# A change to a kernel

A Trainium2 kernel in raw Bass. Each change is traced through the code before it is run; then its result is given, and at the end why.

## The inputs

From the reference program:

~~~python
D_MODEL = 1024
BATCH = 1
SEQ = 512
DEPTH = 2
DEC_BATCH = 8
DEC_SEQ = 8
PAST_LEN = 256
PAGE_SIZE = 128
EPS = 1e-6
DN_HEADS = 4
DN_HEAD_DIM = 128
DN_WIDTH = DN_HEADS * DN_HEAD_DIM
CONV_WIDTH = 4
DN_CHUNK = 64
SWA_GROUPS = ((128, 1), (512, 4), (2048, 16))
N_SWA_GROUPS = len(SWA_GROUPS)
SWA_HEADS = 4
SWA_HEAD_DIM = 64
SWA_WIDTH = N_SWA_GROUPS * SWA_HEADS * SWA_HEAD_DIM
SWA_OUT = SWA_HEADS * SWA_HEAD_DIM
SWA_BLOCK = 128
ROPE_THETA = 10000.0
POOL_WINDOWS = (2, 4, 8, 16)
N_POOL_GROUPS = len(POOL_WINDOWS)
POOL_GROUP = 384
POOL_WIDTH = N_POOL_GROUPS * POOL_GROUP
POOL_BUF = max(POOL_WINDOWS) - 1
N_BRANCH = 3
IN_SIZES = (3 * DN_WIDTH, DN_WIDTH, DN_HEADS, DN_HEADS, 3 * SWA_WIDTH, POOL_WIDTH, N_BRANCH * D_MODEL)
IN_COLS = sum(IN_SIZES)
PEER_KEYS = 128
PEER_EXPERTS = PEER_KEYS * PEER_KEYS
PEER_HEADS = 8
PEER_TOPK = 16
PEER_DKEY = 256
PEER_BLOCK = 128
kernel_name = "hybrid_deltanet_dilated_pool_peer_step"
~~~

The reference program's inputs, by name, type and shape:

~~~text
x_prompt: float32 [1, 512, 1024]
x_sample: float32 [8, 8, 1024]
state_delta: float32 [2, 8, 4, 128, 128]
state_conv: float32 [2, 8, 3, 1536]
cache_win0: float32 [2, 8, 128, 2, 4, 64]
cache_win1: float32 [2, 8, 256, 2, 4, 64]
cache_win2: float32 [2, 8, 256, 2, 4, 64]
state_pool: float32 [2, 8, 15, 1536]
norm_mix: float32 [2, 1024]
w_in: float32 [2, 1024, 8968]
conv_w: float32 [2, 4, 1536]
a_log: float32 [2, 4]
dt_bias: float32 [2, 4]
dn_norm: float32 [2, 128]
w_pool: float32 [2, 4, 384, 384]
pool_scale: float32 [2, 1536]
w_branch: float32 [2, 2304, 1024]
w_out: float32 [2, 1024, 1024]
norm_ffn: float32 [2, 1024]
peer_query: float32 [2, 1024, 2048]
peer_subkeys: float32 [2, 2, 128, 128]
peer_up: float32 [2, 16384, 1024]
peer_down: float32 [2, 16384, 1024]
norm_final: float32 [1024]
~~~

## The kernel

This version passes the check below. Parts that the changes do not touch are left out, as marked.

~~~python
import itertools
import math
import numpy as np
from contextlib import ExitStack
import concourse.bass as bass
from concourse import mybir
F32 = mybir.dt.float32
U32 = mybir.dt.uint32
ALU = mybir.AluOpType
ACT = mybir.ActivationFunctionType
AX = mybir.AxisListType
D = 1024
DEPTH = 2
SEQ, NB, NT = 512, 8, 8
PAST = 256
EPS = 1e-6
H, HD = 4, 128
# ... lines 18 to 20 left out
SLOTS, SD = 4, 64
SW = len(GROUPS) * SLOTS * SD
# ... lines 23 to 30 left out
KEYS, PH, TOPK = 128, 8, 16
EXPERTS = KEYS * KEYS
NQ = PH * 2
P = 128
TILES = 5
KT = D // P
NS = NB * NT
TOK = SEQ + NS
HALF = TOK // 2
# ... lines 40 to 45 left out
def cols(n):
    return slice(n * P, n * P + ROWS[n])
# ... lines 48 to 57 left out
def constants():
# ... lines 59 to 74 left out
    seg = [(k >= q), (k <= q)]
    for _, dil in GROUPS[1:]:
# ... lines 77 to 79 left out
    t, quad = i[:, None] % NT, i[:, None] // 32
    seg = [np.arange(128)[None] >= t]
    for _, dil in GROUPS[1:]:
        seg.append((PAST + t - np.arange(PAST)[None]) % dil == 0)
    k = np.arange(32)[None]
    for _, dil in GROUPS:
# ... lines 86 to 93 left out
    put("count", np.tile(np.stack(cnt)[None], (P, 1, 1)))
# ... lines 95 to 113 left out
        self.pe_a = make("pe_a")
        self.pe_b = make("pe_b")
        self.pe_c = make("pe_c")
        self.pe_d = make("pe_d")
        self.pe_e = make("pe_e")
        self.act_a = make("act_a")
        self.act_b = make("act_b")
# ... lines 121 to 123 left out
        self.dve_a = make("dve_a")
        self.dve_b = make("dve_b")
        self.dve_c = make("dve_c")
# ... lines 127 to 188 left out
AT_MIX, AT_LATE, AT_WORK = 0, 8192, 16384
AT_OC = AT_WORK + 16384
class Room:
    def __init__(self, nc, at, end):
        self.nc, self.at, self.end = nc, at, end
    def __call__(self, name, shape, dt=F32):
        at = self.at
# ... lines 196 to 215 left out
def ident(g, rows=P):
    return table(g, "ident", rows)[:, 0:rows]
# ... lines 218 to 222 left out
    g.turn = 1 - g.turn
    g.s = g.sets[g.turn]
def clear_other_set(pool, g):
    for first, last in g.runs[1 - g.turn]:
        pool.sem_clear(range(first, last + 1))
def clear_single(pool, runs):
    for first, last in runs:
# ... lines 230 to 301 left out
        last = nc.tensor.matmul(part_b(g, u), weights(k), rhs(k)[:, HALF:TOK], start=k == 0, stop=k == nk - 1)
# ... lines 303 to 503 left out
def delta_chunks(nc, g, t, o, l, zT, cc, vecs, ab, heads, gb, sb, slab):
# ... lines 505 to 510 left out
    qT = lambda n, h: cc[:, h, cols(n)]
# ... lines 512 to 517 left out
    bank = lambda b, r, w: g.ps[0:r, b, 0:H * w].rearrange("p (h c) -> p h c", h=H)
    depth = [LEVELS, LEVELS, LEVELS, LEVELS, 3]
    steps = [[(n, k - 1 - n) for n in reversed(range(TILES)) if 0 <= k - 1 - n < depth[n]] for k in range(TILES + LEVELS)]
    units = [unit for step in steps for unit in step]
# ... lines 522 to 527 left out
    turn = lambda unit: units.index(unit) % 2 if units.index(unit) >= wide else 0
# ... lines 529 to 535 left out
    with nc.Block() as block:
        @block.tensor
        def _(pe):
# ... lines 539 to 568 left out
            def update(n, j):
# ... lines 570 to 588 left out
                if j > 0:
# ... lines 590 to 594 left out
                    last.then_inc(s.pe_b, 1)
# ... lines 596 to 619 left out
        def _(act):
            link = Link(act, s.link_act)
            act.wait_ge(s.dve_b, 1)
            link(nc.scalar.activation(ab[:, :, 0:4], ab[:, :, 0:4], ACT.Exp, scale=-1.0))
            link(nc.scalar.activation(heads[:, 0:4], heads[:, 0:4], ACT.Exp))
            nc.scalar.activation(gb[:, :, 4:8], ab[:, :, 4:8], ACT.Exp, scale=-1.0).then_inc(s.act_b, 1)
            nc.scalar.activation(ab[:, :, 0:4], ab[:, :, 0:4], ACT.Ln, bias=1.0).then_inc(s.act_b, 1)
            for u in range(2 * TILES):
                n, v = u // 2, u % 2
                act.wait_ge(s.pe_e, u + 1)
                nc.scalar.copy((vrow if v else krow)[0:ROWS[n], n, :], g.ps[0:ROWS[n], u % 2, :]).then_inc(s.act_e, 1)
            for k, step in enumerate(steps):
                if k < TILES:
# ... lines 633 to 636 left out
                    if n >= 2:
                        act.wait_ge(s.dve_c, n - 1)
                    nc.scalar.activation(egr[:, (n % 2) * 512:(n % 2) * 512 + H * r].rearrange("p (h c) -> p h c", h=H),
                                         bank(2, P, r), ACT.Exp).then_inc(s.act_c, 1)
                for n, j in step:
                    if j:
                        act.wait_ge(s.pe_a, mixed((n, j)))
                        if j > 1:
                            act.wait_ge(s.pe_b, mixed((n, j - 1)))
                        nc.scalar.copy(heads_of(mid, n), bank(mid_bank((n, j)), ROWS[n], ROWS[n])).then_inc(s.act_a, 1)
        @block.vector
        def _(dve):
# ... lines 649 to 654 left out
            nc.vector.tensor_tensor(a, a, cl[:, :, 0:4], ALU.max).then_inc(s.dve_b, 1)
            dve.wait_ge(s.act_b, 2)
# ... lines 657 to 670 left out
            def products(n):
                r = ROWS[n]
                dve.wait_ge(s.act_d, 2 * n + 2)
                dve.wait_ge(s.pe_d, n + 1)
                link(nc.vector.tensor_tensor(heads_of(low, n), heads_of(dec, n), bank(3, r, r), ALU.mult))
                link(nc.vector.tensor_tensor(heads_of(low, n), heads_of(low, n), bank(5, r, r), ALU.mult))
                nc.vector.tensor_tensor(heads_of(dec, n), heads_of(dec, n), bank(6, r, r), ALU.mult).then_inc(s.banks_read, 1)
# ... lines 678 to 686 left out
                nc.vector.tensor_tensor(cc[:, 0:H, cols(n)], cc[:, 0:H, cols(n)], e, ALU.mult).then_inc(s.dve_c, 1)
            def update(n, j):
                r = ROWS[n]
                if j < LEVELS - 1:
# ... lines 691 to 693 left out
                    nc.vector.tensor_tensor(heads_of(inv, n), bc(ident(g, r), 1, H) if j == 0 else heads_of(inv, n),
                                            bank(inv_bank((n, j)), r, r), ALU.subtract).then_inc(s.inv_done, 1)
                if j > 0:
                    dve.wait_ge(s.pe_b, mixed((n, j)))
                    nc.vector.tensor_tensor(heads_of(invT, n), heads_of(invT, n), bank(invT_bank((n, j)), r, r), ALU.subtract
                                            ).then_inc(s.dve_a, 1)
# ... lines 700 to 706 left out
        def _(pool):
# ... lines 708 to 714 left out
            def scale_rows(n):
                r = ROWS[n]
                pool.wait_ge(s.dve_c, n + 1)
# ... lines 718 to 722 left out
            for k, step in enumerate(steps):
                for n, j in step:
# ... lines 725 to 729 left out
                    else:
                        pool.wait_ge(s.pe_a, mixed((n, j - 1)))
# ... lines 732 to 756 left out
    with nc.Block() as block:
        @block.sync
        def _(sp):
# ... lines 760 to 762 left out
            sp.wait_ge(s.dve_b, 4)
            sp.dma_start(layer(o["delta_p"], l)[0].rearrange("h d e -> d h e"), state[:, 0]).then_inc(s.delta_stored, 16)
            for h in range(H):
                sp.wait_ge(s.dve_c, 2 * h + 2)
                sp.dma_start(sd_out[:, h].rearrange("b d e -> d b e"), st[:, h]).then_inc(s.delta_stored, 16)
        @block.tensor
        def _(pe):
            def carried(n):
                pe.wait_ge(s.dve_b, n)
# ... lines 772 to 788 left out
            def outputs(n):
# ... lines 790 to 798 left out
                last.then_inc(s.pe_d, 1)
# ... lines 800 to 808 left out
            def sample_rows(of):
# ... lines 810 to 814 left out
                last.then_inc(s.pe_b, 1)
# ... lines 816 to 820 left out
            def sample_queries():
                pe.wait_ge(s.act_b, 2)
                sample_rows(lambda h: cc[:, h, SEQ:TOK])
            def sample_values():
# ... lines 825 to 829 left out
                last.then_inc(s.pe_b, 1)
            def sample_outputs():
                pe.wait_ge(s.act_b, 5)
# ... lines 833 to 838 left out
                last.then_inc(s.pe_b, 1)
# ... lines 840 to 843 left out
            def sample_states(u):
# ... lines 845 to 847 left out
                if u >= 2:
                    pe.wait_ge(s.dve_c, u - 1)
                nc.tensor.matmul(g.ps[:, 5 + half, :], krow[own, 4, h * HD:(h + 1) * HD], spread_new[own, h].rearrange("p b e -> p (b e)"),
                                 start=True, stop=True).then_inc(s.pe_a, 1)
# ... lines 852 to 891 left out
        def _(pool):
# ... lines 893 to 902 left out
            pool.wait_ge(s.pe_b, 2)
            decayed(0)
            decayed(1)
            pool.wait_ge(s.act_b, 5)
# ... lines 907 to 914 left out
        def _(act):
# ... lines 916 to 920 left out
            def squares(n):
                act.wait_ge(s.pe_d, n + 1)
# ... lines 923 to 934 left out
            act.wait_ge(s.pe_b, 1)
            for half in range(2):
                nc.scalar.copy(carried_rows[:, half], g.ps[:, sample_bank[half], :]).then_inc(s.act_b, 1)
            squares(1)
            roots(1)
            act.wait_ge(s.pe_b, 2)
            for half in range(2):
                nc.scalar.copy(query_rows[:, half], g.ps[:, sample_bank[half], :]).then_inc(s.act_b, 1)
            act.wait_ge(s.pe_b, 3)
            nc.scalar.copy(sample_new, bank(6, NS, HD)).then_inc(s.act_b, 1)
            squares(2)
            roots(2)
            act.wait_ge(s.pe_b, 4)
# ... lines 948 to 953 left out
        def _(dve):
            link = Link(dve, s.link_dve)
            def new_values(n):
                dve.wait_ge(s.x_sum, n)
                dve.wait_ge(s.u_copied, n + 1)
                if n >= 3:
                    dve.wait_ge(s.pe_d, n - 1)
                nc.vector.tensor_tensor(vnew[:, n % 2], u_rows[:, n], bank(2, P, HD), ALU.add).then_inc(s.dve_d, 1)
            def next_state(n):
                dve.wait_ge(s.pe_c, n + 1)
                if n:
                    dve.wait_ge(s.pe_d, n)
                to = state[:, (n + 1) % 2]
                if n == 0:
                    nc.vector.tensor_copy(to, bank(4, P, HD)).then_inc(s.dve_b, 1)
# ... lines 969 to 975 left out
                last.then_inc(s.dve_b, 1)
# ... lines 977 to 990 left out
            def sample_state(u):
# ... lines 992 to 994 left out
                dve.wait_ge(s.pe_a, u + 1)
                nc.vector.tensor_tensor(part, part, g.ps[:, 5 + half, :].rearrange("p (b e) -> p b e", b=4), ALU.add).then_inc(s.dve_c, 1)
            for n in range(4):
                dve.wait_ge(s.u_sum, n + 1)
                nc.vector.tensor_copy(u_rows[:, n], bank(6 + n % 2, P, HD)).then_inc(s.u_copied, 1)
# ... lines 1000 to 1015 left out
            nc.vector.tensor_tensor(g.oa[:, :, cols(4)], bank(7, P, NS), z_of(4), ALU.mult).then_inc(s.link_dve, 1)
# ... lines 1017 to 1038 left out
class Gates:
# ... lines 1040 to 1053 left out
    def project(self, pe, v, bank=7, behind=0):
        nc, g, s = self.nc, self.g, self.g.s
        i, at = v // 2, v % 2 * HALF
# ... lines 1057 to 1060 left out
        for k in range(KT):
            last = nc.tensor.matmul(g.ps[:, bank, 0:HALF], self.ring[:, i % GATE_RING, k, :], g.hT[:, k, at:at + HALF],
                                    start=k == 0, stop=k == KT - 1)
        last.then_inc(s.gate_sum, 1)
    def copy(self, act, v, bank=7):
        g, s = self.g, self.g.s
        i, at = v // 2, v % 2 * HALF
        if v % 2 == 0 and (self.l or i >= GATE_OUT):
            act.wait_ge(s.gate_stored[i % GATE_OUT], 16 * (self.l * (GATE_UNITS // GATE_OUT) + i // GATE_OUT))
        act.wait_ge(s.gate_sum, self.l * 2 * GATE_UNITS + v + 1)
        self.nc.scalar.copy(self.out[:, i % GATE_OUT, at:at + HALF], g.ps[:, bank, 0:HALF]).then_inc(s.gate_copied, 1)
AT_VALUES, AT_SLAB = AT_LATE + 1536, AT_LATE + 4608
# ... lines 1073 to 1076 left out
def window_stage(nc, g, t, o, l, slots, slab):
    late, sb = g.space(AT_LATE), g.space(AT_WORK)
    vals_s, qkT_s = late("vals_s", [P, SW]), late("qkT_s", [P, 12, NS])
    vals = g.space(AT_VALUES)("vals", [P, 4, SW])
    gates = Gates(nc, g, t, l, sb)
    turned = sb.above()
    qkT = sb("qkT", [P, 12, SEQ])
    window_in(nc, g, t, o, l, slab, vals, vals_s, qkT, qkT_s, gates, sb.above())
# ... lines 1085 to 1087 left out
    window_prompt(nc, g, o, l, vals, vals_s, qkT, gates, caches, g.space(AT_PROMPT))
    next_semaphores(g)
    window_samples(nc, g, t, l, vals_s, qkT_s, gates, caches, turned, g.space(AT_VALUES), places, slots)
# ... lines 1091 to 1093 left out
def store_rows(eng, o, l, kv, rows, done):
    heads2 = lambda ap: ap.rearrange("b t v h d -> b t v (h d)")
    count = 0
    for i in range(3):
        for n in range(3 if i == 0 else 0, 4):
            at = n * P if i else 0
            eng.dma_start(heads2(layer(o[f"win{i}_p"], l))[0, at:at + P, kv], rows(n, i)).then_inc(done, 16)
            count += 16
        keep = min(GROUPS[i][0], PAST + NT)
        eng.dma_start(heads2(layer(o[f"win{i}_s"], l))[:, keep - NT:keep, kv], rows(4, i)).then_inc(done, 16)
        count += 16
    assert count == VALUE_STORES
def window_in(nc, g, t, o, l, slab, vals, vals_s, qkT, qkT_s, gates, sb):
# ... lines 1107 to 1113 left out
    value = lambda n: vals[:, n] if n < 4 else vals_s[0:NS]
    turned = lambda n: qkT[:, :, cols(n)] if n < 4 else qkT_s
    with nc.Block() as block:
        @block.sync
        def _(sp):
# ... lines 1119 to 1122 left out
            sp.wait_ge(s.dve_a, 2 * TILES)
            store_rows(sp, o, l, 0, lambda n, i: qk[0:ROWS[n], n, SW + i * 256:SW + (i + 1) * 256], s.keys_stored)
        @block.gpsimd
        def _(pool):
            clear_other_set(pool, g)
            pool.wait_ge(s.delta_stored, DELTA_STORES * (l + 1))
            for n in range(TILES):
                r = ROWS[n]
                pool.wait_ge(s.act_b, 3 * TILES + n + 1)
                if n >= 2:
                    pool.wait_ge(s.dve_a, 2 * (n - 1))
                nc.gpsimd.tensor_tensor(work(n, 2), half(n, 1), trig("sin", n), ALU.mult).then_inc(s.pool_a, 1)
                nc.gpsimd.tensor_tensor(work(n, 3), half(n, 1), trig("cos", n), ALU.mult).then_inc(s.pool_a, 1)
            for i in range(GATE_RING):
                gates.load(pool, i)
# ... lines 1138 to 1140 left out
        def _(pe):
            for i in range(6):
# ... lines 1143 to 1147 left out
                for n in range(TILES):
                    u = i * TILES + n
                    if u >= 4:
                        pe.wait_ge(s.act_b, u - 3)
                    for k in range(KT):
                        if n < 4:
                            last = nc.tensor.matmul(g.ps[0:P, u % 4, 0:WB], g.hT[:, k, cols(n)], w[:, k, :],
                                                    start=k == 0, stop=k == KT - 1)
                        else:
                            for a in range(2):
                                last = nc.tensor.matmul(g.ps[a * NS:(a + 1) * NS, u % 4, 0:WB // 2], g.hT[:, k, cols(n)],
                                                        w[:, k, a * (WB // 2):(a + 1) * (WB // 2)], start=k == 0, stop=k == KT - 1)
                    last.then_inc(s.pe_a, 1)
                    if i == 5:
                        pe.wait_ge(s.dve_a, 2 * n + 2)
                        for j in range(3):
# ... lines 1164 to 1166 left out
                            for c in range(4):
                                k = 4 * j + c
                                last = nc.tensor.transpose(g.ps[:, 4 + v % 4, c * P:c * P + ROWS[n]], qk[0:ROWS[n], n, k * P:(k + 1) * P],
                                                           ident(g, ROWS[n]))
                            last.then_inc(s.pe_b, 1)
                if i < 5:
                    pe.wait_ge(s.pe_a, (i + 1) * TILES)
                    pe.sem_inc(s.slab_free, 1)
        @block.scalar
        def _(act):
            for i in range(6):
                for n in range(TILES):
                    u, r = i * TILES + n, ROWS[n]
                    act.wait_ge(s.pe_a, u + 1)
                    dst = qk[0:r, n, i * WB:(i + 1) * WB] if i < 4 else value(n)[:, (i - 4) * WB:(i - 3) * WB]
                    if n < 4:
                        nc.scalar.copy(dst, g.ps[0:r, u % 4, 0:WB]).then_inc(s.act_b, 1)
                    else:
                        nc.scalar.copy(dst[:, 0:WB // 2], g.ps[0:NS, u % 4, 0:WB // 2]).then_inc(s.link_act, 1)
                        nc.scalar.copy(dst[:, WB // 2:WB], g.ps[NS:P, u % 4, 0:WB // 2]).then_inc(s.act_b, 1)
                    if i == 5 and n == 0:
                        act.wait_ge(s.delta_stored, DELTA_STORES * (l + 1))
                    for j in range(3 if i == 5 else 0):
                        v = 3 * n + j
                        act.wait_ge(s.pe_b, v + 1)
                        nc.scalar.copy(turned(n)[:, 4 * j:4 * j + 4, :],
                                       g.ps[:, 4 + v % 4, :].rearrange("p (k c) -> p k c", k=4)[:, :, 0:ROWS[n]]).then_inc(s.act_c, 1)
        @block.vector
        def _(dve):
            link = Link(dve, s.link_dve)
            dve.wait_ge(s.delta_stored, DELTA_STORES * (l + 1))
            for n in range(TILES):
                dve.wait_ge(s.act_b, 3 * TILES + n + 1)
                link(nc.vector.tensor_tensor(work(n, 0), half(n, 0), trig("cos", n), ALU.mult))
                link(nc.vector.tensor_tensor(work(n, 1), half(n, 0), trig("sin", n), ALU.mult))
                dve.wait_ge(s.pool_a, 2 * n + 2)
                nc.vector.tensor_tensor(half(n, 0), work(n, 0), work(n, 2), ALU.subtract).then_inc(s.dve_a, 1)
                nc.vector.tensor_tensor(half(n, 1), work(n, 1), work(n, 3), ALU.add).then_inc(s.dve_a, 1)
SEG = (0, 256, 768, 1280)
LEN_S = (128, 256, 256)
def window_prompt(nc, g, o, l, vals, vals_s, qkT, gates, caches, sb):
    s = g.s
    sc, pT = sb("sc", [P, 2, 1280]), sb("pT", [P, 2, 10, P])
    stat = sb("stat", [P, 2, 4])
    units = [(n, h) for n in range(4) for h in range(SLOTS)]
    qT = lambda n, i, h: qkT[(h % 2) * SD:(h % 2 + 1) * SD, 2 * i + h // 2, cols(n)]
    kTt = lambda m0, m1, i, h: qkT[(h % 2) * SD:(h % 2 + 1) * SD, 6 + 2 * i + h // 2, m0 * P:m1 * P]
    def segments(n):
        out, at = [], 0
        for i in range(3):
            m0 = max(0, n - 1) if i == 0 else 0
            w = (n + 1 - m0) * P
            out.append((i, m0, n + 1 - m0, at, SEG[i + 1] - w))
            at += w
# ... lines 1221 to 1226 stand in the diff
        def _(sp):
            store_rows(sp, o, l, 1, lambda n, i: (vals[:, n] if n < 4 else vals_s[0:NS])[:, i * 256:(i + 1) * 256], s.values_stored)
            sp.wait_ge(s.keys_stored, (l + 1) * VALUE_STORES)
            caches.ahead(sp)
        @block.gpsimd
        def _(pool):
            clear_other_set(pool, g)
            clear_single(pool, g.mixing_runs)
            for i in range(len(units)):
                gates.store(pool, i)
            pool.wait_ge(s.values_stored, (l + 1) * VALUE_STORES)
# ... lines 1238 to 1282 stand in the diff
        def _(act):
            quad = 0
            def exps(u):
                n, h = units[u]
                w = segments(n)[1]
                act.wait_ge(s.dve_d, u + 1)
                nc.scalar.activation(sc[:, u % 2, 0:w], sc[:, u % 2, 0:w], ACT.Exp, bias=stat[:, u % 2, 1:2], scale=SD ** -0.5,
                                     accum_out=stat[:, u % 2, 2:3]).then_inc(s.act_a, 1)
            exps(0)
            for u in range(len(units)):
# ... lines 1293 to 1320 stand in the diff
                dve.wait_ge(s.dve_a, u + 1)
                link(nc.vector.reduce_max(stat[:, u % 2, 0:1], sc[:, u % 2, 0:w], AX.X))
                nc.vector.tensor_scalar(stat[:, u % 2, 1:2], stat[:, u % 2, 0:1], -SD ** -0.5, None, ALU.mult).then_inc(s.dve_d, 1)
# ... lines 1324 to 1330 stand in the diff
                if u + 1 < len(units):
                    first(u + 1)
                dve.wait_ge(s.act_a, u + 1)
                link(nc.vector.reciprocal(stat[:, u % 2, 3:4], stat[:, u % 2, 2:3]))
                nc.vector.tensor_scalar(sc[:, u % 2, 0:w], sc[:, u % 2, 0:w], stat[:, u % 2, 3:4], None, ALU.mult).then_inc(s.dve_b, 1)
                if u % 2 == 0 and u:
                    last(u // 2 - 1)
            last(len(units) // 2 - 1)
QUAD = 4
KEY_RING = 3
S_CACHED, S_OWN = 5 * P, QUAD * NT
S_WIDTH = S_CACHED + 3 * S_OWN
S_UNITS = [(half, pair) for half in range(2) for pair in range(2)]
CACHE_TILES = [(0, 0), (1, 0), (1, 1), (2, 0), (2, 1)]
def cache_rows(t, l, i):
    return layer(t[f"cache_win{i}"], l).rearrange("b t v h d -> b t v (h d)")
class Caches:
    def __init__(self, g, t, l, sb):
        self.g, self.t, self.l = g, t, l
        self.keys = sb("kc", [P, KEY_RING, 5, 256])
        self.values = [sb("vc", [P, QUAD, 5, 256]), sb("vc", [P, QUAD, 5, 256])]
    def load_keys(self, sp, b, sem):
        for i, (j0, j1) in enumerate(((0, 1), (1, 3), (3, 5))):
            sp.dma_start(self.keys[:, b % KEY_RING, j0:j1],
                         cache_rows(self.t, self.l, i)[b, 0:(j1 - j0) * P, 0].rearrange("(m p) c -> p m c", p=P)).then_inc(sem, 16)
    def load_values(self, sp, half, sem):
        for j, (i, m) in enumerate(CACHE_TILES):
            sp.dma_start(self.values[half][:, :, j], cache_rows(self.t, self.l, i)[half * QUAD:(half + 1) * QUAD, m * P:(m + 1) * P, 1]
                         .rearrange("b p c -> p b c")).then_inc(sem, 16)
    def ahead(self, sp):
        for b in range(KEY_RING):
            self.load_keys(sp, b, self.g.s.loaded2)
        self.load_values(sp, 0, self.g.s.loaded2)
        sp.wait_ge(self.g.s.loaded2, 48 * KEY_RING + 80)
def window_samples(nc, g, t, l, vals_s, qkT_s, gates, caches, turned, low, high, slots):
    s = g.s
    kTc = turned("kTc", [P, 10 * QUAD, P])
    apart = low("apart", [P, 6, NB, QUAD, NT])
    pT = high("pT", [P, 2, 8, P])
    sc, stat = [low("sc", [P, S_WIDTH]), high("sc", [P, S_WIDTH])], low("stat", [P, 2, 4])
    key_rows = (s.slab0, s.slab1, s.map0)
    mask = table(g, "smask")
# ... lines 1373 to 1376 left out
    with nc.Block() as block:
        @block.gpsimd
        def _(pool):
            clear_other_set(pool, g)
            for i in range(first_gate // 2, GATE_UNITS):
                gates.store(pool, i)
        @block.sync
        def _(sp):
            for b in range(KEY_RING, NB):
                sp.wait_ge(s.pe_a, (10 * (b - KEY_RING) + 9) // 4 + 1)
# ... lines 1387 to 1391 left out
        def _(pe):
            def keys(q):
                if q >= 2:
                    pe.wait_ge((s.act_a, s.dve_a)[q % 2], (q - 2) // 2 + 1)
                for e in range(4 * q, 4 * q + 4):
# ... lines 1397 to 1399 left out
                    last = nc.tensor.transpose(g.ps[:, q % 2, (e % 4) * P:(e % 4 + 1) * P],
                                               caches.keys[:, b % KEY_RING, j, pair * P:(pair + 1) * P], ident(g))
                last.then_inc(s.pe_a, 1)
            def gate(i):
                gates.project(pe, first_gate + i, gate_bank(i), 1 if gate_bank(i - 1) != gate_bank(i) and i > 9 else 0)
            def scores(u):
                half, pair = S_UNITS[u]
                bank = score_bank(u)
                if pair == 0:
                    pe.wait_ge(s.act_a, 5 * (half + 1))
                    pe.wait_ge(s.dve_a, 5 * (half + 1))
                if u == 0:
                    pe.wait_ge(s.copied, 2)
                if u >= 2:
                    pe.wait_ge(s.act_c, u - 1)
                    pe.wait_ge(s.dve_c, u - 1)
                for j, (i, m) in enumerate(CACHE_TILES):
                    for c in range(QUAD):
                        to = g.ps[32 * c:32 * c + 32, bank + j // 4, (j % 4) * P:(j % 4 + 1) * P]
                        nc.tensor.matmul(to, apart[:, 2 * i + pair, half * QUAD + c].rearrange("p a t -> p (a t)"),
                                         kTc[:, 10 * c + 2 * j + pair, :], start=True, stop=True)
                for i in range(3):
                    for c in range(QUAD):
                        to = g.ps[32 * c:32 * c + 32, bank + 1, P + i * S_OWN:P + (i + 1) * S_OWN]
                        last = nc.tensor.matmul(to, apart[:, 2 * i + pair, half * QUAD + c].rearrange("p a t -> p (a t)"),
                                                qkT_s[:, 6 + 2 * i + pair, half * S_OWN:(half + 1) * S_OWN], start=True, stop=True)
                last.then_inc(s.pe_b, 1)
            def turn(u):
                half = S_UNITS[u][0]
                bank, own = score_bank(u), slice(half * S_OWN, (half + 1) * S_OWN)
                pe.wait_ge(s.dve_d, u + 1)
                for j in range(5):
                    nc.tensor.transpose(g.ps[:, bank + j // 4, (j % 4) * P:(j % 4 + 1) * P], sc[u % 2][:, j * P:(j + 1) * P], ident(g))
                for i in range(3):
                    last = nc.tensor.matmul(g.ps[own, bank + 1, (1 + i) * P:(2 + i) * P],
                                            sc[u % 2][:, S_CACHED + i * S_OWN:S_CACHED + (i + 1) * S_OWN], ident(g), start=True, stop=True)
                last.then_inc(s.pe_d, 1)
            def values(u):
                half, pair = S_UNITS[u]
                own = slice(half * S_OWN, (half + 1) * S_OWN)
                pe.wait_ge(s.act_c, u + 1)
                pe.wait_ge(s.dve_c, u + 1)
# ... lines 1442 to 1445 left out
                for i in range(3):
                    nc.tensor.matmul(g.ps[:, 2, 0:P], vals_s[own, i * 256 + pair * P:i * 256 + (pair + 1) * P], pT[own, u % 2, 5 + i, :],
                                     start=i == 0, stop=False)
                for c in range(QUAD):
                    for j in range(5):
                        last = nc.tensor.matmul(g.ps[:, 2, 32 * c:32 * c + 32], caches.values[half][:, c, j, pair * P:(pair + 1) * P],
                                                pT[:, u % 2, j, 32 * c:32 * c + 32], start=False, stop=j == 4 and c == QUAD - 1)
# ... lines 1453 to 1459 left out
            scores(0)
            scores(1)
# ... lines 1462 to 1465 left out
            turn(0)
# ... lines 1467 to 1472 left out
            turn(1)
# ... lines 1474 to 1478 left out
            scores(2)
            scores(3)
            gate(7)
            gate(8)
            turn(2)
            gate(9)
            values(2)
            turn(3)
# ... lines 1487 to 1491 left out
        def _(act):
            def keys(q):
                act.wait_ge(s.pe_a, q + 1)
                if q == 10:
                    act.wait_ge(s.pe_b, 2)
                nc.scalar.copy(key_group(q), g.ps[:, 0, :].rearrange("p (k c) -> p k c", k=4)).then_inc(s.act_a, 1)
            def gate(i):
                gates.copy(act, first_gate + i, gate_bank(i))
            def exps(u):
                act.wait_ge(s.dve_e, u + 1)
                nc.scalar.activation(sc[u % 2][:], sc[u % 2][:], ACT.Exp, bias=stat[:, u % 2, 1:2], scale=SD ** -0.5,
                                     accum_out=stat[:, u % 2, 2:3]).then_inc(s.act_b, 1)
            def turned(u):
                act.wait_ge(s.pe_d, u + 1)
                if u >= 2:
                    act.wait_ge(s.pe_e, u - 1)
                nc.scalar.copy(pT[:, u % 2, 0:4], g.ps[:, score_bank(u), :].rearrange("p (k c) -> p k c", k=4)).then_inc(s.act_c, 1)
# ... lines 1509 to 1537 left out
        def _(dve):
            link = Link(dve, s.link_dve)
            def keys(q):
                dve.wait_ge(s.pe_a, q + 1)
                if q == 11:
                    dve.wait_ge(s.pe_b, 2)
                nc.vector.tensor_copy(key_group(q), g.ps[:, 1, :].rearrange("p (k c) -> p k c", k=4)).then_inc(s.dve_a, 1)
            def first(u):
                bank = score_bank(u)
                dve.wait_ge(s.pe_b, u + 1)
                if u >= 2:
                    dve.wait_ge(s.pe_d, u - 1)
                nc.vector.tensor_tensor(sc[u % 2][:, 0:512], g.ps[:, bank, :], mask[:, 0:512], ALU.add).then_inc(s.dve_b, 1)
                nc.vector.tensor_tensor(sc[u % 2][:, 512:S_WIDTH], g.ps[:, bank + 1, 0:S_WIDTH - 512], mask[:, 512:S_WIDTH], ALU.add
                                        ).then_inc(s.dve_b, 1)
                dve.wait_ge(s.dve_b, 2 * u + 2)
                link(nc.vector.reduce_max(stat[:, u % 2, 0:1], sc[u % 2][:], AX.X))
                nc.vector.tensor_scalar(stat[:, u % 2, 1:2], stat[:, u % 2, 0:1], -SD ** -0.5, None, ALU.mult).then_inc(s.dve_e, 1)
            def normalise(u):
                dve.wait_ge(s.act_b, u + 1)
                link(nc.vector.reciprocal(stat[:, u % 2, 3:4], stat[:, u % 2, 2:3]))
                nc.vector.tensor_scalar(sc[u % 2][:], sc[u % 2][:], stat[:, u % 2, 3:4], None, ALU.mult).then_inc(s.dve_d, 1)
            def turned(u):
                half, bank = S_UNITS[u][0], score_bank(u) + 1
                own = slice(half * S_OWN, (half + 1) * S_OWN)
                dve.wait_ge(s.pe_d, u + 1)
                if u >= 2:
                    dve.wait_ge(s.pe_e, u - 1)
                nc.vector.tensor_copy(pT[:, u % 2, 4], g.ps[:, bank, 0:P]).then_inc(s.link_dve, 1)
                link.n += 1
                nc.vector.tensor_copy(pT[own, u % 2, 5:8], g.ps[own, bank, P:4 * P].rearrange("p (k c) -> p k c", k=3)).then_inc(s.dve_c, 1)
                dve.wait_ge(s.link_dve, link.n)
            def out(u):
                half, pair = S_UNITS[u]
                at = SEQ + half * S_OWN
# ... lines 1573 to 1622 left out
def pool_stage(nc, g, t, o, l, oc, slots, merge):
# ... lines 1624 to 1639 left out
    with nc.Block() as block:
        @block.sync
        def _(sp):
# ... lines 1643 to 1649 left out
            sp.wait_ge(s.pe_d, 6)
# ... lines 1651 to 1655 left out
            sp.wait_ge(s.pe_d, 12)
# ... lines 1657 to 1666 left out
        def _(pool):
# ... lines 1668 to 1673 left out
            for k in range(G):
                i = k % 2
                pool.wait_ge(s.dve_a, 6 * k + 6)
# ... lines 1677 to 1682 left out
        def _(pe):
            def old_rows(k):
# ... lines 1685 to 1687 left out
                elif k == 1:
                    pe.wait_ge(s.dve_b, 1)
# ... lines 1690 to 1694 left out
                last.then_inc(s.pe_b, 1)
            def tails(k):
                pe.wait_ge(s.pool_a, 2 * k + 2)
                pe.wait_ge(s.dve_b, min(k + 2, G))
# ... lines 1699 to 1701 left out
            def maps(k):
                pe.wait_ge(maps_in[k % 2], 16 * (k // 2 + 1))
                pe.wait_ge(s.dve_c, 3 * k + 3)
                for c in range(3):
                    for a in range(2):
# ... lines 1707 to 1712 left out
                        last.then_inc(s.pe_d, 1)
            def raw(p):
# ... lines 1715 to 1720 left out
                if p >= 2:
                    pe.wait_ge(s.act_a, p - 1)
                    pe.wait_ge(s.dve_a, 2 * (p - 1))
# ... lines 1724 to 1727 left out
                last.then_inc(s.pe_a, 1)
                if p % 4 == 3:
                    pe.wait_ge(s.pe_a, p + 1)
# ... lines 1731 to 1746 left out
        def _(act):
            def raw(p):
                k, c = p // 3, unit(p)[1]
                if k >= 2:
                    act.wait_ge(s.dve_c, 3 * (k - 1))
                    act.wait_ge(s.pool_a, 2 * (k - 1))
                act.wait_ge(s.pe_a, p + 1)
                nc.scalar.copy(ext[:, k % 2, c, PBUF:PBUF + HALF], bank_a(p)).then_inc(s.act_a, 1)
            def rows(k):
                gi = group(k)
                act.wait_ge(s.pe_c, k + 1)
                nc.scalar.copy(new[:, gi * PG:(gi + 1) * PG], g.ps[0:PBUF + NS, 7, 0:PG]).then_inc(s.act_c, 1)
            def scale(k):
                for c in range(3):
                    u = 3 * group(k) + c
                    for a in range(2):
                        m = 6 * k + 2 * c + a
                        act.wait_ge(s.pe_d, m + 1)
# ... lines 1765 to 1777 left out
        def _(dve):
            link = Link(dve, s.link_dve)
            o_c, _ = CONST["count"]
            def old_rows(k):
                dve.wait_ge(s.pe_b, k + 1)
                if k >= 2:
                    dve.wait_ge(s.pool_a, 2 * (k - 1))
                nc.vector.tensor_copy(ext[:, k % 2, :, UP:UW].rearrange("p c (b j) -> p c b j", b=NB)[:, :, :, 0:PBUF],
                                      g.ps[:, 7, 0:360].rearrange("p (c b j) -> p c b j", c=3, b=NB)).then_inc(s.dve_b, 1)
            def raw(p):
                k, c = p // 3, unit(p)[1]
                dve.wait_ge(s.pe_a, p + 1)
                nc.vector.tensor_copy(ext[:, k % 2, c, PBUF + HALF:UP], bank_b(p)[:, 0:SEQ - HALF]).then_inc(s.dve_a, 1)
                nc.vector.tensor_copy(smp(k % 2, c)[:, :, PBUF:], bank_b(p)[:, SEQ - HALF:HALF].rearrange("p (b j) -> p b j", b=NB)
                                      ).then_inc(s.dve_a, 1)
            def means(p):
# ... lines 1794 to 1796 left out
                dve.wait_ge(s.dve_a, 2 * p + 2)
                dve.wait_ge(s.dve_b, k + 1)
# ... lines 1799 to 1803 left out
                if k >= 2:
                    dve.wait_ge(s.pe_d, 6 * (k - 1))
# ... lines 1806 to 1813 left out
                nc.vector.tensor_tensor(d[:, 0:16], d[:, 0:16], e[:, PBUF:PBUF + 16], ALU.subtract).then_inc(s.dve_c, 1)
# ... lines 1815 to 1842 left out
class Output:
# ... lines 1844 to 1852 left out
        self.units = len(self.columns)
    def place(self, n):
        return self.ORDER.index(n)
    def added(self, n):
        return 2 * (self.place(n) + 1)
    def bank(self, n, i):
# ... lines 1859 to 1867 left out
    def turn(self, pe, n):
        nc, g, s, v, r = self.nc, self.g, self.g.s, self.place(n), ROWS[n]
        pe.wait_ge(s.normed, v + 1)
        if v >= 2:
            pe.wait_ge(s.hT_a, v - 1)
            pe.wait_ge(s.hT_b, v - 1)
        for k in range(KT):
            last = nc.tensor.transpose(g.ps[:, 2 * (v % 2) + k // 4, (k % 4) * P:(k % 4) * P + r], self.rows[0:r, n, k * P:(k + 1) * P], ident(g, r))
        last.then_inc(s.turned, 1)
# ... lines 1877 to 1932 left out
    def vector(self, dve, link):
# ... lines 1934 to 1946 left out
        for v, n in enumerate(self.ORDER):
            r, root = ROWS[n], self.ss[0:ROWS[n], n:n + 1]
            for i in range(2):
                part = g.x[0:r, n, i * 512:(i + 1) * 512]
                dve.wait_ge(s.out_sum, 2 * v + (2 if n == 4 else i + 1))
                at = i * NS if n == 4 else 0
                nc.vector.tensor_tensor(part, part, g.ps[at:at + r, self.bank(n, i), :], ALU.add).then_inc(s.x_added, 1)
# ... lines 1954 to 1964 left out
class Late:
    def __init__(self, room):
        self.places = room[:].rearrange("p (i d) -> p i d", i=LATE)
        parts, at = [], 0
# ... lines 1969 to 1977 left out
        self.nc, self.g, self.sc, self.sc0, self.ids, self.gates = nc, g, sc, sc0, ids, gates
        self.top, self.at = sb("top", [P, 2, TOPK]), sb("at", [P, 2, TOPK], U32)
# ... lines 1980 to 2034 left out
CHOICES = PH * TOPK
# ... lines 2036 to 2043 left out
EARLY, LATE = 8, 4
# ... lines 2045 to 2051 left out
PLACE = [place_of(q) for q in range(PAIRS)]
# ... lines 2053 to 2055 left out
def score_expert_stage(nc, g, t, l, rows, sc, sc0, ids, gates, router, late, w_q, out, sb):
# ... lines 2057 to 2059 left out
    early, qT = g.space(AT_WORK)("early", [P, EARLY, 2 * D]), sb("qT", [P, 2, TOK])
    dot, gel, weight = (sb(name, [P, 2, GROUP]) for name in ("dot", "gel", "weight"))
    diag = sb("diag", [P, DIAGS, P])
    place = lambda q: early[:, PLACE[q]] if PLACE[q] < EARLY else late.places[:, PLACE[q] - EARLY]
# ... lines 2064 to 2078 left out
    with nc.Block() as block:
# ... lines 2080 to 2144 left out
        def _(act):
# ... lines 2146 to 2154 left out
            def scores(u):
                act.wait_ge(s.pe_b, u + 1)
                if u >= 2:
                    if u >= 4:
                        act.wait_ge(s.routed, TOGETHER * (u // 2 - 2) + 1)
                    nc.scalar.copy(sc0[:, u // 2 % 2, u % 2, :], g.ps[:, 6, 0:P]).then_inc(s.scored0, 1)
                nc.scalar.copy(sc[:, 0:3, u, :], g.ps[:, 6, P:].rearrange("p (n k) -> p n k", n=3)).then_inc(s.scored, 1)
                nc.scalar.copy(sc[0:NS, 3, u, :], g.ps[0:NS, 7, 0:P]).then_inc(s.scored, 1)
# ... lines 2163 to 2210 left out
        def _(pe):
# ... lines 2212 to 2224 left out
            def scores(u):
                pe.wait_ge(s.act_a, asked(u))
                if u:
                    pe.wait_ge(s.scored, 2 * u)
                pe.wait_ge(s.scored0, max(u, 2))
                for n in range(1 if u < 2 else 0, TILES):
                    last = nc.tensor.matmul(g.ps[0:ROWS[n], 6 + n // 4, (n % 4) * P:(n % 4 + 1) * P], qT[:, u % 2, cols(n)],
                                            late.keysT[:, u % 2, :], start=True, stop=True)
                last.then_inc(s.pe_b, 1)
# ... lines 2234 to 2285 left out
def build(nc, t, o):
    with ExitStack() as ctx:
        g = State()
        sb = lambda name, shape, dt=F32: ctx.enter_context(nc.sbuf_tensor(fresh(name), shape, dt))
# ... lines 2290 to 2306 left out
        (keep, _), (mixing, of_mixing), (experts, of_experts) = common(), common(), common()
# ... lines 2308 to 2315 left out
        g.sets, g.runs, g.turn = [made for made, _ in pairs], [runs for _, runs in pairs], 0
# ... lines 2317 to 2321 left out
        g.before = sb("before", [P, 1])
# ... lines 2323 to 2325 left out
        g.ps = ctx.enter_context(nc.psum_tensor("ps", [P, 8, 512], F32))
# ... lines 2327 to 2339 left out
        for l in range(DEPTH):
# ... lines 2341 to 2351 left out
            rows, ids, gates = ffn("rows", [P, TILES, D]), ffn("ids", [P, TILES, CHOICES], U32), ffn("gates", [P, TILES, CHOICES])
            sc, sc0 = g.space(AT_MIX)("sc", [P, TILES - 1, NQ, KEYS]), ffn("sc", [P, 2, 2, KEYS])
# ... lines 2354 to 2393 left out
~~~

## The check

Each version is built for the chip and then run in the instruction-level simulator with its race detector on. The run must end, and the outputs must be finite and agree with the reference within bounds. A version can fail by a data race, a semaphore race, a deadlock, NaN or inf, wrong values, a read of memory that it has not written, or a refusal by the build. The simulator fills memory that was never written with NaN and refuses most reads of bytes that still belong to an earlier tile.

## Change 1, to the kernel above

~~~diff
--- before.py
+++ after.py
@@ -1221,6 +1221,8 @@
         return out, at
     tiles_of = lambda n: [(i, m0 + j) for i, m0, m, _, _ in segments(n)[0] for j in range(m)]
     quads = list(itertools.accumulate(-(-len(tiles_of(n)) // 4) for n, _ in units))
+    place = lambda a, i: (4, a * 256) if i == 0 else (2 * a + i - 1, 0)
+    quad_bank, value_bank = 5, 6
     mask = table(g, "amask")
     with nc.Block() as block:
         @block.sync
@@ -1238,45 +1240,54 @@
         @block.tensor
         def _(pe):
             quad = [0]
-            def scores(u):
-                n, h = units[u]
-                if u >= 1:
-                    pe.wait_ge(s.dve_a, u)
-                for i, m0, m, at, _ in segments(n)[0]:
-                    last = nc.tensor.matmul(g.ps[:, i, 0:m * P], qT(n, i, h), kTt(m0, m0 + m, i, h), start=True, stop=True)
+            def scores(v):
+                n, h0 = units[2 * v]
+                if v:
+                    pe.wait_ge(s.dve_a, 2 * v)
+                seg = segments(n)[0]
+                for a, k in ((0, 0), (1, 1), (0, 1), (1, 2), (0, 2), (1, 0)):
+                    i, m0, m = seg[k][0:3]
+                    bank, at = place(a, i)
+                    if (a, k) == (1, 0):
+                        pe.wait_ge(s.pe_d, v + 1)
+                    last = nc.tensor.matmul(g.ps[:, bank, at:at + m * P], qT(n, i, h0 + a), kTt(m0, m0 + m, i, h0 + a), start=True, stop=True)
+                    if (a, k) == (0, 0):
+                        last.then_inc(s.pe_d, 1)
                 last.then_inc(s.pe_a, 1)
+            def turn(u, q):
+                m = min(4, len(tiles_of(units[u][0])) - 4 * q)
+                if m <= 0:
+                    return
+                if quad[0]:
+                    pe.wait_ge(s.act_b, quad[0])
+                for j in range(4 * q, 4 * q + m):
+                    last = nc.tensor.transpose(g.ps[:, quad_bank, (j - 4 * q) * P:(j - 4 * q + 1) * P], sc[:, u % 2, j * P:(j + 1) * P], ident(g))
+                last.then_inc(s.pe_b, 1)
+                quad[0] += 1
             def weigh(u):
-                n, h = units[u]
-                tiles = tiles_of(n)
+                pe.wait_ge(s.dve_b, u + 1)
+                turn(u, 0)
+                if u % 2 == 0 and u + 2 < len(units):
+                    scores(u // 2 + 1)
                 gates.project(pe, 2 * u)
-                pe.wait_ge(s.dve_b, u + 1)
-                for q in range(0, len(tiles), 4):
-                    if quad[0] >= 2:
-                        pe.wait_ge(s.act_b, quad[0] - 1)
-                    for j in range(q, min(q + 4, len(tiles))):
-                        last = nc.tensor.transpose(g.ps[:, 3 + quad[0] % 2, (j - q) * P:(j - q + 1) * P],
-                                                   sc[:, u % 2, j * P:(j + 1) * P], ident(g))
-                    last.then_inc(s.pe_b, 1)
-                    quad[0] += 1
-                if u + 2 < len(units):
-                    scores(u + 2)
+                turn(u, 1)
                 gates.project(pe, 2 * u + 1)
+                turn(u, 2)
                 if u % 2:
                     values(u // 2)
             def values(v):
                 n, h0 = units[2 * v]
                 tiles = tiles_of(n)
                 pe.wait_ge(s.act_b, quads[2 * v + 1])
-                if v >= 2:
-                    pe.wait_ge(s.dve_c, v - 1)
+                if v:
+                    pe.wait_ge(s.dve_c, v)
                 for j, (i, m) in enumerate(tiles):
                     for a in range(2):
                         at = i * 256 + (h0 + a) * SD
-                        last = nc.tensor.matmul(g.ps[a * SD:(a + 1) * SD, 5 + v % 2, 0:P], vals[:, m, at:at + SD], pT[:, a, j, :],
+                        last = nc.tensor.matmul(g.ps[a * SD:(a + 1) * SD, value_bank, 0:P], vals[:, m, at:at + SD], pT[:, a, j, :],
                                                 start=j == 0, stop=j == len(tiles) - 1)
                 last.then_inc(s.pe_c, 1)
             scores(0)
-            scores(1)
             for u in range(len(units)):
                 weigh(u)
         @block.scalar
@@ -1293,28 +1304,30 @@
                 n, h = units[u]
                 if u + 1 < len(units):
                     exps(u + 1)
-                gates.copy(act, 2 * u)
                 count = segments(n)[1] // P
                 if u >= 2:
                     act.wait_ge(s.pe_c, u // 2)
-                for q in range(0, count, 4):
-                    m = min(4, count - q)
-                    act.wait_ge(s.pe_b, quad + 1)
-                    nc.scalar.copy(pT[:, u % 2, q:q + m, :], g.ps[:, 3 + quad % 2, 0:m * P].rearrange("p (k c) -> p k c", k=m)
-                                   ).then_inc(s.act_b, 1)
-                    quad += 1
-                gates.copy(act, 2 * u + 1)
+                for q in range(3):
+                    m = min(4, count - 4 * q)
+                    if m > 0:
+                        act.wait_ge(s.pe_b, quad + 1)
+                        nc.scalar.copy(pT[:, u % 2, 4 * q:4 * q + m, :], g.ps[:, quad_bank, 0:m * P].rearrange("p (k c) -> p k c", k=m)
+                                       ).then_inc(s.act_b, 1)
+                        quad += 1
+                    if q < 2:
+                        gates.copy(act, 2 * u + q)
         @block.vector
         def _(dve):
             link = Link(dve, s.link_dve)
             def first(u):
                 n, h = units[u]
                 seg, w = segments(n)
-                dve.wait_ge(s.pe_a, u + 1)
+                dve.wait_ge(s.pe_a, u // 2 + 1)
                 if u >= 2:
                     dve.wait_ge(s.pe_b, quads[u - 2])
                 for i, m0, m, at, mk in seg:
-                    last = nc.vector.tensor_tensor(sc[:, u % 2, at:at + m * P], g.ps[:, i, 0:m * P], mask[:, mk:mk + m * P], ALU.add)
+                    bank, here = place(u % 2, i)
+                    last = nc.vector.tensor_tensor(sc[:, u % 2, at:at + m * P], g.ps[:, bank, here:here + m * P], mask[:, mk:mk + m * P], ALU.add)
                     if i < 2:
                         link(last)
                 last.then_inc(s.dve_a, 1)
@@ -1324,7 +1337,7 @@
             def last(v):
                 n, h0 = units[2 * v]
                 dve.wait_ge(s.pe_c, v + 1)
-                nc.vector.tensor_copy(g.ob[:, h0 // 2, cols(n)], g.ps[:, 5 + v % 2, 0:P]).then_inc(s.dve_c, 1)
+                nc.vector.tensor_copy(g.ob[:, h0 // 2, cols(n)], g.ps[:, value_bank, 0:P]).then_inc(s.dve_c, 1)
             first(0)
             for u in range(len(units)):
                 w = segments(units[u][0])[1]
~~~

### Trace

1. The hunks, in order.
 - Hunk 1 adds `place`, `quad_bank` 5 and `value_bank` 6. Segment 0 of both heads goes to bank 4 (columns 0 and 256). Segments 1 and 2 go to banks 0, 1 for a=0 and banks 2, 3 for a=1.
 - Hunk 2 (tensor): `scores` takes a pair v and touches `dve_a`, `pe_d` and `pe_a`. `turn(u, q)` writes bank 5 and touches `act_b`, `pe_b`. `weigh` is reordered around the gate projections in bank 7. `values` uses bank 6 and waits on `dve_c`.
 - Hunk 3 (scalar): three fixed q positions, reads of bank 5, and gate copies moved after q 0 and q 1.
 - Hunk 3 also (vector): `first` waits for `pe_a` at u // 2 + 1 and reads through `place`.
 - Hunk 4 (vector): `last(v)` reads bank 6.

2. Widths. `segments(n)` gives m for segment 0 as 1, 2, 2, 2, and for segments 1 and 2 as n + 1, up to 4. Segment 0 takes at most 256 columns, so a=0 covers 0:256 and a=1 covers 256:512 of bank 4. The others take at most 512 columns. No matmul crosses a bank, and banks 0 to 7 are each claimed by one role. `units[2 * v]` has h0 of 0 or 2, so `h0 + a` has parity a. The vector side uses `place(u % 2, i)`, and u % 2 is that same parity.

3. Row tiles. `qT` takes partitions 0:64 for even heads and 64:128 for odd ones. Do two row tiles write one bank together? The issue order is (0,0) bank 4, (1,1) bank 2, (0,1) bank 0, (1,2) bank 3, (0,2) bank 1, (1,0) bank 4. Only bank 4 is shared. The Trainium skill's PSUM page says different row tiles may not write one bank at the same time, and that software must order them. Here `pe.wait_ge(s.pe_d, v + 1)` stands before (1,0), and (0,0) carries `last.then_inc(s.pe_d, 1)`. At v=0 the wait is for 1, at v=3 for 4, at v=7 for 8, and each call gives one increment. The increment sits on the matmul itself, so it means completion. Ordered.

4. Is `pe_d` clean and free? No other printed line of this stage uses it. It is made beside `pe_a`, `pe_b` and `pe_c`, which this stage already uses from the same set. `clear_other_set` in `window_in` clears the set that is not current; the switch before `window_prompt` lies in left-out lines, but `pe_a` depends on it in the same way. The following `window_samples`, which waits for `pe_d` from 1, runs after `next_semaphores(g)` on the other set. That set is cleared during `window_prompt`, which now uses `pe_d` only in its own set. The values do not mix.

5. Written bits in bank 4. (1,0) has start=True, so it clears the bits of the whole bank. Does that hurt columns 0:256? That page says only bits are cleared, not data. (0,0) was complete with stop=True and nothing accumulates onto it afterwards. The vector engine then reads intact data.

6. One increment for six matmuls: `last.then_inc(s.pe_a, 1)` is on (1,0), the last issued. The Trainium skill's TensorE page states that matmuls start and complete in program order, tiles included, so this one completion covers the five before it. `first(0)` and `first(1)` wait for 1, `first(8)` and `first(9)` for 5, `first(14)` and `first(15)` for 8. There are eight calls: one at the start and those in weigh(0), weigh(2), ..., weigh(12). Weigh(14) fails `u + 2 < len(units)`. The counts agree.

7. Reuse of banks 0 to 4. `scores(v)` waits for `dve_a` 2 * v. `first` links the reads of segments 0 and 1 and puts `dve_a` on the third, so 2 means both heads of pair 0 have been read out. scores(1) writes only afterwards; scores(7) waits for 14. This covers vector reads against tensor writes, and also row tiles across pairs.

8. Bank 5. `turn` waits for `act_b` at `quad[0]` when nonzero, so every earlier group has been copied. Tile counts are 3, 6, 8, 10 for n = 0..3, giving 1, 2, 2, 3 groups. On both sides group q exists only where count - 4 * q is positive: for n=0, q=1 gives -1 and both skip; for n=3, q=2 gives 2 and both act. The scalar engine waits for `pe_b` quad + 1, matching the total of `turn` increments. `quads` uses the same ceilings, so `first(u)` waiting for `pe_b` at quads[u - 2] still protects `sc[:, u % 2]`.

9. Does scores inside weigh close a cycle? Weigh(0) waits for `dve_b` 1. The vector trip u=0 issues `first(1)` before that normalise, and `first(1)` needs only `pe_a` 1. Thus `dve_a` 2 arrives and scores(1) proceeds. Vector trip u=1 starts with `first(2)`: it needs `pe_a` 2, just given, and `pe_b` quads[0] = 1, given by turn(0, 0). A middle trip, u=9: `first(10)` needs `pe_a` 6 from scores(5) in weigh(8), and both groups of unit 8, also in weigh(8). Turn(8, 1) needs the scalar copy of turn(8, 0), which follows exps(9), needing `first(9)`, already issued in vector trip 8. No cycle.

10. Gates against the single quad bank. Tensor order for unit u is turn 0, (scores), project 2u, turn 1, project 2u+1, turn 2. Scalar order is group 0, copy 2u, group 1, copy 2u+1, group 2. These are the same sequence, so each wait for a free bank looks back only to an earlier item. Project 2u at worst needs copy 2u-1, in scalar trip u-1, whose partners were issued in weigh(u - 1). The waits inside `project` are left out; the printed part keeps its order 0, 1, ..., 31. The pool's stores still follow copies in unit order.

11. Bank 6. `values(v)` waits for `dve_c` v, so `last(v - 1)` has read the bank. `last(v - 1)` is issued in vector trip 2v after normalise(2v), and values(v) comes at the end of weigh(2v + 1), which waited for `dve_b` 2v + 2. `last(v - 1)` itself needs `pe_c` v from weigh(2v - 1). For v=7, last(6) is in trip 14, and the final `last(7)` follows the loop. For `pT`, the scalar engine waits for `pe_c` u // 2: at u=2 and u=3 that is 1, so values(0) has read both halves. values(7) waits for `act_b` quads[15], the full count. Does this wait block scalar progress? Scalar trip 16 does not exist, and at v=3 the scalar trip 8 waits for `pe_c` 4 while values(3) needs only groups up to unit 7 and last(2) in vector trip 6. Closed.

12. Accumulation in bank 6: a=0 writes partitions 0:64, a=1 writes 64:128. These are different quadrants, so each start clears only its own bits, and both use all 128 rows as contraction. Vector and scalar operands stay legal: one PSUM input per vector instruction, fp32 outputs to SBUF. Space in SBUF is unchanged.

13. Weighing: no fault remains. The riskiest new access is (1,0) writing bank 4 from another row tile beside (0,0); `pe.wait_ge(s.pe_d, v + 1)` closes it. The next is scores(v + 1) in the middle of weigh, closed by `pe.wait_ge(s.dve_a, 2 * v)`. The remaining risk lies in the left-out gate waits and the set handling. The forecast is that the version passes.

Verdict before the run: it passes the check (chance of passing: 91 in 100).

### Result

The version passed the check. It also gave the right result on a Trainium2 chip.

## Why change 1 passed

A near version failed with a data race:

~~~text
PsumBankConflict: PSUM bank conflict (core 0): PE WRITE(ps) and the earlier DVE READ(ps) both use PSUM bank 3, partitions 0-31, and nothing orders them: the earlier instruction is DVE instruction #362 and engine PE is only synchronized with DVE instructions through #361.
Prior Instruction I-4293 : DVE TensorTensor wait:S[pe_b_0]>=2 out=[dt.float32@sc_1_3335_set+1280:[[2560, 128], [1, 128]]] in=[dt.float32@ps_set+1536:[[4096, 128], [1, 128]], dt.float32@consts_sb_1_set+1792:[[4280, 128], [1, 128]]] op=AluOpType.add  update:S[link_dve_0]++1
[cut]
~~~

From that version to this one (the hunks that bear on the fault; one other is left out):

~~~diff
--- before.py
+++ after.py
@@ -1222,6 +1222,6 @@
     tiles_of = lambda n: [(i, m0 + j) for i, m0, m, _, _ in segments(n)[0] for j in range(m)]
     quads = list(itertools.accumulate(-(-len(tiles_of(n)) // 4) for n, _ in units))
-    place = lambda a, i: 3 * a + i
-    quad_bank, value_bank, value_at = 6, 3, slice(256, 256 + P)
+    place = lambda a, i: (4, a * 256) if i == 0 else (2 * a + i - 1, 0)
+    quad_bank, value_bank = 5, 6
     mask = table(g, "amask")
     with nc.Block() as block:
@@ -1246,8 +1246,12 @@
                     pe.wait_ge(s.dve_a, 2 * v)
                 seg = segments(n)[0]
-                for x in range(3):
-                    for a in range(2):
-                        i, m0, m = seg[(1, 2, 0)[(x + a) % 3]][0:3]
-                        last = nc.tensor.matmul(g.ps[:, place(a, i), 0:m * P], qT(n, i, h0 + a), kTt(m0, m0 + m, i, h0 + a), start=True, stop=True)
+                for a, k in ((0, 0), (1, 1), (0, 1), (1, 2), (0, 2), (1, 0)):
+                    i, m0, m = seg[k][0:3]
+                    bank, at = place(a, i)
+                    if (a, k) == (1, 0):
+                        pe.wait_ge(s.pe_d, v + 1)
+                    last = nc.tensor.matmul(g.ps[:, bank, at:at + m * P], qT(n, i, h0 + a), kTt(m0, m0 + m, i, h0 + a), start=True, stop=True)
+                    if (a, k) == (0, 0):
+                        last.then_inc(s.pe_d, 1)
                 last.then_inc(s.pe_a, 1)
             def turn(u, q):
@@ -1281,5 +1285,5 @@
                     for a in range(2):
                         at = i * 256 + (h0 + a) * SD
-                        last = nc.tensor.matmul(g.ps[a * SD:(a + 1) * SD, value_bank, value_at], vals[:, m, at:at + SD], pT[:, a, j, :],
+                        last = nc.tensor.matmul(g.ps[a * SD:(a + 1) * SD, value_bank, 0:P], vals[:, m, at:at + SD], pT[:, a, j, :],
                                                 start=j == 0, stop=j == len(tiles) - 1)
                 last.then_inc(s.pe_c, 1)
@@ -1323,5 +1327,6 @@
                     dve.wait_ge(s.pe_b, quads[u - 2])
                 for i, m0, m, at, mk in seg:
-                    last = nc.vector.tensor_tensor(sc[:, u % 2, at:at + m * P], g.ps[:, place(u % 2, i), 0:m * P], mask[:, mk:mk + m * P], ALU.add)
+                    bank, here = place(u % 2, i)
+                    last = nc.vector.tensor_tensor(sc[:, u % 2, at:at + m * P], g.ps[:, bank, here:here + m * P], mask[:, mk:mk + m * P], ALU.add)
                     if i < 2:
                         link(last)
~~~

The change packs the stage's scores, quads, values and gates into eight banks. It is easiest to break where one bank serves two roles. Here `quad_bank, value_bank = 5, 6` gives the values a bank of their own, guarded by `pe.wait_ge(s.dve_c, v)`. Banks 0 to 4 are rewritten only by `scores`, after `pe.wait_ge(s.dve_a, 2 * v)`.

The near version had `place = lambda a, i: 3 * a + i` and `value_bank` 3, so segment 0 of odd heads shared bank 3 with the values. The message's read has input `ps_set+1536` (bank 3), output `sc_1_3335_set+1280` (second half of `sc`, segment 0), width 128, and waits for `pe_b_0` at 2, which is `quads[1]`. That is `first(3)`. The write is `values(0)` on its a=0 half: the next `scores` call, `scores(2)`, waits for `dve_a` 4, which covers `first(3)`. Tensor has then waited for `dve_b` 2, the end of vector trip 1 (#361 fits), while `first(3)` opens trip 2 as #362. Disjoint columns do not help: by the message and the Trainium skill's PSUM page, the unit is bank and quadrant.

The one bank still shared by two row tiles, bank 4, is ordered by `pe.wait_ge(s.pe_d, v + 1)`. The same page requires that ordering. Omitting it was not run.

The trace in hindsight. Steps 7 and 11 decide the point the near run exposes: banks 0 to 4 wait for `dve_a`, bank 6 waits for `dve_c`, and step 2 gives each bank one role. Step 3 decides bank 4. Steps 4 and 10 rested partly on left-out lines (the set switch before the stage and the waits inside `project`); the simulator pass settles those for the checker, and the chip run shows a right result there.

To carry over. When PSUM roles are repacked, list for each bank every writer and reader of all roles, and check that the writer's wait covers the latest read of that bank, even at disjoint columns. Where two row tiles of one tiling mode write one bank and quadrant, look for a completion wait or an explicit drain between them.
